# A change to a kernel

A Trainium2 kernel in raw Bass. Each change is traced through the code before it is run; then its result is given, and at the end why.

## The inputs

From the reference program:

~~~python
D_MODEL = 1024
BATCH = 1
SEQ = 512
DEPTH = 2
GRID_W = 64
CTX_LEN = 256
HEAD_DIM = 128
A_Q_HEADS = 4
A_KV_HEADS = 2
B_Q_HEADS = 4
B_KV_HEADS = 2
A_GROUP = A_Q_HEADS // A_KV_HEADS
B_GROUP = B_Q_HEADS // B_KV_HEADS
A_QW = A_Q_HEADS * HEAD_DIM
A_KVW = A_KV_HEADS * HEAD_DIM
B_QW = B_Q_HEADS * HEAD_DIM
B_KVW = B_KV_HEADS * HEAD_DIM
ATTN_SECTIONS = (A_QW, A_KVW, A_KVW, B_QW, B_KVW, B_KVW)
ATTN_IN = A_QW + 2 * A_KVW + B_QW + 2 * B_KVW
ATTN_MIX = A_QW + B_QW
ATTN_SCALE = HEAD_DIM ** -0.5
Q_BLOCK = 128
WINDOW = 128
ROPE_THETA = 10000.0
ROPE_AXIS_DIM = HEAD_DIM // 2
GLA_HEADS = 4
GLA_KEY_DIM = D_MODEL // 2
GLA_VAL_DIM = D_MODEL
GLA_DK = GLA_KEY_DIM // GLA_HEADS
GLA_DV = GLA_VAL_DIM // GLA_HEADS
GLA_IN = 2 * GLA_KEY_DIM + 2 * GLA_VAL_DIM
GLA_GATE_RANK = 16
GLA_GATE_NORM = 16.0
GLA_CHUNK = 64
D_FF = 2816
CONV_W = 3
N_ATTN_LAYERS = (DEPTH + 1) // 2
N_GLA_LAYERS = DEPTH // 2
DEEPNORM_ALPHA = (2 * DEPTH) ** 0.25
EPS = 1e-6
def setup_inputs(seed: int = 0) -> dict:
    key = jax.random.key(seed)
    ks = jax.random.split(key, 23)
    def nrm(k, shape, scale):
        return jax.random.normal(k, shape, jnp.float32) * scale
    d, f = D_MODEL, D_FF
    na, ng = N_ATTN_LAYERS, N_GLA_LAYERS
    return {
        'x': nrm(ks[0], (BATCH, SEQ, d), 1.0),
        'c': nrm(ks[1], (BATCH, d), 1.0),
        'ctx': nrm(ks[2], (BATCH, CTX_LEN, d), 1.0),
        'c_ctx': nrm(ks[3], (d,), 1.0),
        'ada_w': nrm(ks[4], (DEPTH, d, 6 * d), 0.5 * d ** -0.5),
        'ada_b': nrm(ks[5], (DEPTH, 6 * d), 0.01),
        'ln_g': 1.0 + nrm(ks[6], (DEPTH, 2, d), 0.02),
        'ln_b': nrm(ks[7], (DEPTH, 2, d), 0.02),
        'ffn_w_up': nrm(ks[8], (DEPTH, d, 2 * f), d ** -0.5),
        'ffn_conv_w': nrm(ks[9], (DEPTH, CONV_W, 2 * f), CONV_W ** -0.5),
        'ffn_conv_b': nrm(ks[10], (DEPTH, 2 * f), 0.01),
        'ffn_w_down': nrm(ks[11], (DEPTH, f, d), DEEPNORM_BETA * f ** -0.5),
        'attn_w_in': nrm(ks[12], (na, d, ATTN_IN), d ** -0.5),
        'attn_q_norm': 1.0 + nrm(ks[13], (na, HEAD_DIM), 0.02),
        'attn_k_norm': 1.0 + nrm(ks[14], (na, HEAD_DIM), 0.02),
        'attn_sink': nrm(ks[15], (na, B_Q_HEADS), 0.5),
        'attn_w_out': nrm(ks[16], (na, ATTN_MIX, d), DEEPNORM_BETA * ATTN_MIX ** -0.5),
        'gla_w_in': nrm(ks[17], (ng, d, GLA_IN), d ** -0.5),
        'gla_w_a1': nrm(ks[18], (ng, 2, d, GLA_GATE_RANK), d ** -0.5),
        'gla_w_a2': nrm(ks[19], (ng, 2, GLA_GATE_RANK, GLA_KEY_DIM), GLA_GATE_RANK ** -0.5),
        'gla_b_a': 1.0 + nrm(ks[20], (ng, 2, GLA_KEY_DIM), 0.5),
        'gla_head_norm': 1.0 + nrm(ks[21], (ng, GLA_DV), 0.02),
        'gla_w_out': nrm(ks[22], (ng, GLA_VAL_DIM, d), DEEPNORM_BETA * GLA_VAL_DIM ** -0.5),
    }
def setup_inputs(seed=0):
    import zlib
    import numpy as np
    out = dict(_drawn_inputs(seed))
    spreads = {}
    factors = {'ctx': 4.134,
     'c_ctx': 3.07,
     'ada_b': 8.0,
     'ffn_conv_b': 25.443,
     'attn_q_norm': 8.0,
     'attn_k_norm': 8.0,
     'attn_sink': 64.0,
     'gla_w_a1': 3.751,
     'gla_w_a2': 3.864,
     'gla_b_a': 3.005,
     'gla_head_norm': 46.752}
    for name, (base, spread) in spreads.items():
        noise = np.random.default_rng([zlib.crc32(name.encode()), seed]).standard_normal(out[name].shape)
        drawn = base * np.exp(spread * noise) if base else spread * noise
        out[name] = jnp.asarray(drawn.astype(out[name].dtype))
    for name, factor in factors.items():
        out[name] = (out[name] * factor).astype(out[name].dtype)
    return out
~~~

## The kernel

This version passes the check below. Parts that the changes do not touch are left out, as marked.

~~~python
from contextlib import ExitStack, nullcontext
import concourse.bass as bass
from concourse import mybir
FP32 = mybir.dt.float32
FP32R = mybir.dt.float32r
ALU = mybir.AluOpType
ACT = mybir.ActivationFunctionType
AX = mybir.AxisListType
P = 128
D_MODEL = 1024
KT = D_MODEL // P
LAT = 512
CTX = 256
TOK = LAT + CTX
GRID_W = 64
HEAD_DIM = 128
# ... lines 17 to 20 left out
FT = D_FF // P
FF_GROUPS = (8, 8, 6)
CONV_W = 3
# ... lines 24 to 32 left out
ATTN_COLS = [0, 1, 2, 3, 4, 5, 8, 9, 10, 11, 12, 13, 6, 7, 14, 15]
# ... lines 34 to 45 left out
ADA_TILES = 48
SH1, SC1, G1, SH2, SC2, G2 = range(0, ADA_TILES, KT)
FIRST_PAIRS = [(first + 2 * m) // 2 for m in range(KT // 2) for first in (SH1, SC1)]
# ... lines 49 to 51 left out
VEC = {}
# ... lines 53 to 57 left out
class Order:
    def __init__(self, engine, sem):
        self.engine, self.sem, self.n, self.extra = engine, sem, 0, 0
    def mark(self, instruction):
        instruction.then_inc(self.sem, 1)
        self.n += 1
        return self.n + self.extra
    def wait(self, value=None):
        self.engine.wait_ge(self.sem, self.n + self.extra if value is None else value)
# ... lines 67 to 71 left out
def trunk(nc, x_in, vec_in, rep_in, slabs_in, first_in, ada_in, rope_in, band_in, eye_in, a2_in, level_in, out):
    ctx = ExitStack()
    with ctx:
# ... lines 75 to 83 left out
        h_res = place("h_res", [KT, TOK])
        x_at = top[0]
        x_hi = place("x_hi", [KT, TOK], FP32R)
        x_lo = place("x_lo", [KT, TOK], FP32R)
# ... lines 88 to 95 left out
        ada_w = [place(f"ada_w{j}", [2, KT * P]) for j in range(2)]
# ... lines 97 to 99 left out
        mods = place("mods", [2, ADA_TILES, 2])
        cond = place("cond", [KT, 2])
        cond_rep_at = top[0]
        cond_rep = place("cond_rep", [2, KT * P])
        mean_w = place("mean_w", [1])
        ones = place("ones", [1])
        ada_raw = place("ada_raw", [2, 2, 2])
# ... lines 107 to 113 left out
        def scratch(at, *shapes, dtype=FP32):
            got = []
# ... lines 116 to 149 left out
        both_b = nc.alloc_sbuf_tensor_at("both_b", [P, 2, LAT], FP32, offset=raw_at + 3 * 4 * KT * P)
        k_tok = nc.alloc_sbuf_tensor_at("k_tok", [P, 5, P], FP32, offset=raw_at)
        [level_f], _ = scratch(gla_at, ("level_f", [2 * GLA_LEVELS, P]))
        [chunk_sum, decay], _ = scratch(sums_at, ("chunk_sum", [2, GLA_HEADS, 6]), ("decay", [2, GLA_HEADS, 6]))
        [o_hi2, o_lo2], at = scratch(x_at, ("o_hi2", [KT, LAT]), ("o_lo2", [KT, LAT]), dtype=FP32R)
# ... lines 155 to 161 stand in the diff
                 "probs_done", "turned", "turn_copied", "pv_done", "pv_copied", "o_hi", "residual", "summed",
                 "stat_done", "h_ready", "mod_f", "x_hi_done", "centred", "std_done", "lin_done", "silu_done",
                 "acc_free", "hid_split", "a2_in", "level_in", "level_done", "low_done", "logit_done",
                 "abs_done", "log_done", "ld_done", "diff_done", "fade_done", "both_done", "gram_done",
                 "level_used", "q_diff", "q_exp", "q_done", "k_diff", "k_exp", "k_done", "k_turned",
# ... lines 167 to 170 left out
        sem = {n: ctx.enter_context(nc.semaphore(n)) for n in names}
        raw_in = [ctx.enter_context(nc.semaphore(f"raw_in{j}")) for j in range(4)]
        ada_in_sem = [ctx.enter_context(nc.semaphore(f"ada_in{j}")) for j in range(2)]
        x_loaded = [ctx.enter_context(nc.semaphore(f"x_loaded{j}")) for j in range(KT // 2)]
# ... lines 175 to 180 left out
        def tile_of(n, tokens):
            return h_res[:, bass.ds(n, 1), 0:tokens].rearrange("p a b -> p (a b)")
        def square(h):
            return square_a[:, h % 3, :]
        def col(name, k=0, n=1):
            return vec[:, bass.ds(VEC[name] + k, n)]
        HALVES = ((0, LAT), (LAT, TOK))
        LEVELS = 1 + 2 * GLA_LEVELS
        SCAN = ((4, 5, 0, 1, 2), (5, 4, 3, 2, 1))
        STATE = ((3, 0, 1, 2, 3), (0, 3, 2, 1, 0))
        def state(z, c):
            return h_res[:, 4 * z + c, LAT:TOK]
        def ada_bank(buffer):
            return pm[2][:, 512 * (buffer % 2):512 * (buffer % 2) + 4]
        def spread_r(a, b):
            return pm[2][:, a:b]
        def spread_m(a, b):
            return pm[3][:, a:b]
        def state_sum(j):
            return (pm[1][:, 256 * j:256 * (j + 1)] if j < 4 else pm[3][:, 0:256])
        def both(m):
            return both_a[:, 0, :] if m % 3 == 2 else both_b[:, m % 3, :]
        def level_bank(n):
            return pm[0][:, 512 * (n % 2):512 * (n % 2) + LAT]
        def segments(b, z, h, src=None):
            m = 1 << b
            v = (cum[:, z, h, 0:LAT] if src is None else src).rearrange("p (n t) -> p n t", t=2 * m)
            mid = m - 1 if z == 0 else m
            return v[:, :, 0:m], v[:, :, m:2 * m], v[:, :, mid:mid + 1].to_broadcast([P, LAT // (2 * m), m])
        def chunks(v):
            return v.rearrange("p (n t) -> p n t", t=GLA_CHUNK)
# ... lines 212 to 218 stand in the diff
                sp.dma_start(raw[slot][:, :], slabs_in[s]).then_inc(raw_in[slot], 16)
            def ada_load(n, slot, taken=None):
                sp.wait_ge(sem["ada_taken"], n - 1 if taken is None else taken)
                sp.dma_start(ada_w[slot][:, :, :].rearrange("p a b -> p (a b)"), ada_in[n]).then_inc(ada_in_sem[slot], 16)
            for m in range(KT // 2):
                for j in (2 * m + 1, 2 * m):
                    sp.dma_start(ada_w[j][:, :, :].rearrange("p a b -> p (a b)"), (first_in[m] if j % 2 == 0 else ada_in[FIRST_PAIRS[j]])).then_inc(
# ... lines 226 to 232 stand in the diff
            for n in range(2):
                ada_load(8 + n, n)
            with sp.Fori(2, 4) as i:
                for u in range(4):
                    slab_load(4 * i + u, u)
                    if u % 2 == 0:
                        ada_load(2 * i + 6 + u // 2, u // 2)
            for u in range(4):
                slab_load(16 + u, u)
            sp.dma_start(eye[:, :], eye_in).then_inc(sem["const_in"], 16)
            sp.dma_start(band[:, :], band_in).then_inc(sem["const_in"], 16)
            for n in range(14, 16):
                ada_load(n, n % 2)
            for u in range(2):
                slab_load(20 + u, u)
# ... lines 248 to 263 left out
            sp.wait_ge(sem["ada_taken"], ADA_TILES)
            sp.dma_start(a2[0:2 * GLA_RANK, :, :], a2_in).then_inc(sem["a2_in"], 16)
# ... lines 266 to 268 left out
            sp.wait_ge(sem["v_copied"], TOK // P + 8)
            sp.dma_start(level_f[:, :, :], level_in).then_inc(sem["level_in"], 16)
            for u in range(3):
                slab_load(4 * 29 + u, u)
            sp.wait_ge(sem["gram_done"], LEVELS * GLA_HEADS)
            slab_load(4 * 29 + 3, 3)
            sp.wait_ge(sem["s_prod"], 2 * GLA_HEADS)
# ... lines 276 to 279 left out
            for n in range(KT):
                sp.wait_ge(sem["h_ready"], 3 * KT + n + 1)
                sp.dma_start(out[:, n, :], h_res[:, n, 0:LAT]).then_inc(sem["out_done"], 16)
            sp.wait_ge(sem["out_done"], 16 * KT)
        @block.tensor
        def _(pe):
            def slab(base, i, u, hi, lo, tokens, tiles=KT, ready=None, value=0):
                s = base + u + i * 4
                slot, out_p = (base + u) % 2, pm[(base + u) % 2]
                pe.wait_ge(sem["split_lo"], s + 1)
                if not (isinstance(s, int) and s < 2):
                    pe.wait_ge(sem["psum_free"], s - 1)
# ... lines 292 to 300 left out
                last.then_inc(sem["slab_done"], 1)
            def first_slabs(base, hi, lo, tokens, tiles, before=None):
                for n, (k, ready, value) in enumerate(tiles):
                    if before is not None:
                        before(n)
                    if n == 0:
                        pe.wait_ge(sem["split_lo"], base + 2)
                        if base > 0:
                            pe.wait_ge(sem["psum_free"], base)
                    pe.wait_ge(ready, value)
                    ks = slice(k * P, (k + 1) * P)
                    for slot in (base % 2, (base + 1) % 2):
# ... lines 313 to 317 left out
                        if n == KT - 1:
                            last.then_inc(sem["slab_done"], 1)
            def modulated(count):
                return [(k, sem["x_ready"], KT * count + k + 1) for k in range(KT)]
            def spread(dst, per_token):
                return pe.matmul(dst, per_token.to_broadcast([P, P]), eye[:, :], start=True, stop=True)
            def stats(c, tokens=TOK):
# ... lines 325 to 327 left out
                    for t in range(tokens // P):
                        last = pe.matmul(pm[2][:, 6 * j + t:6 * j + t + 1], part[:, t * P:(t + 1) * P], mean_w[:, 0:1],
                                         start=True, stop=True)
                last.then_inc(sem["stat_done"], 1)
                for j, ready, where in ((0, sem["mean_done"], spread_m), (2, sem["r_done"], spread_r)):
                    pe.wait_ge(ready, c + 1)
# ... lines 334 to 350 stand in the diff
                        if m < KT // 2:
                            first_shift(m)
            first_slabs(0, x_hi, x_lo, TOK, modulated(0), before=first_pairs)
            def head_squares(h):
                pe.wait_ge(sem["squared"], h + 1)
                for t in range(TOK // P):
                    last = pe.matmul(pm[3][:, 6 * h + t:6 * h + t + 1], square(h)[:, t * P:(t + 1) * P], ones[:, 0:1],
                                     start=True, stop=True)
                last.then_inc(sem["ssq_done"], 1)
            for s in range(2, 8):
                slab(0, 0, s, x_hi, x_lo, TOK)
                head_squares(s - 2)
            with pe.Fori(2, 4) as i:
                for u in range(4):
                    slab(0, i, u, x_hi, x_lo, TOK)
            pe.wait_ge(sem["const_in"], 48)
            pe.wait_ge(sem["psum_free"], N_ATTN_IN)
# ... lines 368 to 471 left out
                    pe.wait_ge(sem["psum_free"], s_v + u + 1 + 4 * i)
# ... lines 473 to 485 left out
            pe.wait_ge(sem["psum_free"], S_GLA_OUT)
# ... lines 487 to 578 left out
        def _(act):
            order = Order(act, sem["act_seq"])
            def split(s, slot):
                act.wait_ge(raw_in[slot % 4], 16 * (s // 4 + 1) if isinstance(s, int) else s)
                act.activation(w_hi[slot % 2][:, :], raw[slot % 4][:, :], ACT.Copy).then_inc(sem["split_hi"], 1)
            def step(base, i, u, evacuate, first=False):
                s = base + u + 4 * i
                act.wait_ge(sem["slab_done"], s + 1)
# ... lines 587 to 589 left out
                if not (isinstance(s, int) and s + 2 >= N_SLABS):
                    act.wait_ge(raw_in[nxt % 4], 16 * (nxt // 4 + 1) + 16 * i)
                    act.activation(w_hi[nxt % 2][:, :], raw[nxt % 4][:, :], ACT.Copy).then_inc(sem["split_hi"], 1)
                if not first:
                    evacuate(s, i, u, pm[(base + u) % 2])
# ... lines 595 to 602 stand in the diff
                    last = act.activation(mod_t[:, n % 4, a:b], h_res[:, n, a:b], ACT.Identity,
                                          bias=shift[:, n, c:c + 1], scale=scale[:, n, c:c + 1])
                last.then_inc(sem["mod_f"], 1)
            def high_part(n, first, tokens):
# ... lines 607 to 616 stand in the diff
                for u in range(4):
                    step(0, i, u, copy_qkv)
            act.wait_ge(sem["ssq_done"], 6)
            act.wait_ge(sem["roped"], 12)
            act.activation(head_r[:, :, :].rearrange("p a b -> p (a b)"), pm[3][:, 0:36], ACT.Sqrt, bias=col("eps"),
                           scale=1.0 / HEAD_DIM).then_inc(sem["std_done"], 1)
# ... lines 623 to 629 left out
            def out_hi(n):
                u = UNITS[n]
                act.wait_ge(sem["pv_done"], n + 1)
                act.activation(x_hi[:, u["out"], u["q0"]:u["q0"] + P], pm[n % 4][:, TOK:TOK + P], ACT.Copy).then_inc(
                    sem["o_hi"], 1)
            def exponentiate(n):
# ... lines 636 to 641 left out
                act.activation(probs[:, n % 2, 0:width], pm[n % 4][:, 0:width], ACT.Exp, bias=r[:, 1:2],
                               scale=unit_scale(u), accum_out=r[:, 2:3]).then_inc(sem["exp_done"], 1)
                if u["sink"] is not None:
                    act.activation(r[:, 3:4], col("sink", u["sink"]), ACT.Exp, bias=r[:, 1:2], scale=-1.0).then_inc(
# ... lines 646 to 655 left out
            def residual_phase(base, layer, part, tokens, norm=None):
                act.wait_ge(sem["ada_taken"], 12 if base == S_ATTN_OUT else 24 * (layer + 1))
                def evacuate(s, i, u, src):
# ... lines 659 to 663 left out
                    for c, (a, b) in enumerate(halves):
                        last = act.activation(tmp[:, u % 2, a:b], src[:, a:b], ACT.Copy,
                                              scale=mods[:, layer, bass.ds(part + n, 1), c])
                    last.then_inc(sem["psum_free"], 1)
# ... lines 668 to 681 left out
            def norm_phase(c, tokens):
                act.wait_ge(sem["var_done"], c + 1)
                n = tokens // P
                act.activation(small[:, 2, 0:n], small[:, 1, 0:n], ACT.Sqrt, bias=col("eps")).then_inc(sem["std2"], 1)
                if c == 3:
                    for n in range(KT):
                        act.wait_ge(sem["centred"], KT * c + n + 1)
                        act.activation(h_res[:, n, 0:tokens], h_res[:, n, 0:tokens], ACT.Identity, bias=col("ln_b", KT * c + n),
                                       scale=col("ln_g", KT * c + n)).then_inc(sem["h_ready"], 1)
# ... lines 691 to 699 left out
            def ffn(base, layer, tokens):
                s0 = base
                done = FT * layer
                for g, tiles in enumerate(FF_GROUPS):
                    with act.Fori(0, tiles // 2) as i:
                        for u in range(4):
                            def evacuate(s, i, u, src):
# ... lines 707 to 711 left out
                                act.activation(acc[:, 0:tokens], src[:, 0:tokens], ACT.Identity,
                                               bias=vec[:, bass.ds(VEC["conv_b"] + 2 * FT * layer + tile, 1)],
                                               scale=vec[:, bass.ds(VEC["conv_w"] + 2 * FT * (CONV_W * layer + 1) + tile, 1)]
                                               ).then_inc(sem["lin_done"], 1)
                                if u % 2 == 1:
                                    act.wait_ge(sem["psum_free"], s)
                                    act.activation(acc_g[:, 0:tokens], acc_g[:, 0:tokens], ACT.Silu).then_inc(
# ... lines 719 to 729 left out
            def take_low(s, i, u, src):
                act.activation(low[0:2 * GLA_RANK, :], src[0:2 * GLA_RANK, 0:TOK], ACT.Copy).then_inc(sem["psum_free"], 1)
                act.wait_ge(sem["psum_free"], s + 1)
                act.sem_inc(sem["low_done"], 1)
            def take_key(s, i, u, src):
                act.activation(gla_k[:, u - 1, :], src[:, 0:TOK], ACT.Copy).then_inc(sem["psum_free"], 1)
# ... lines 736 to 757 left out
                    act.activation(v_turn[:, u % 2, :], src[:, 0:TOK], ACT.Copy).then_inc(sem["psum_free"], 1)
# ... lines 759 to 768 left out
            def take_query(s, i, u, src):
                act.activation(gla_q[:, u, :], src[:, 0:LAT], ACT.Copy, scale=P ** -0.5).then_inc(sem["psum_free"], 1)
            def take_gate(s, i, u, src):
                act.activation(gla_g[:, bass.ds(4 * i + u, 1), :], src[:, 0:LAT].rearrange("p (a b) -> p a b", a=1),
                               ACT.Silu).then_inc(sem["psum_free"], 1)
# ... lines 774 to 779 left out
            act.activation(decay[:, :, :, :].rearrange("p a b c -> p (a b c)"),
                           chunk_sum[:, :, :, :].rearrange("p a b c -> p (a b c)"), ACT.Exp, scale=INV).then_inc(
                sem["decay_done"], 1)
            act.wait_ge(sem["slab_done"], S_GLA_OUT)
            def key_decay(q):
                h = q // 2
                if q % 2 == 0:
                    act.wait_ge(sem["k_diff"], h + 1)
                    src = k_out[:, :]
                else:
                    act.wait_ge(sem["k_turned"], q)
                    src = cum[:, 1, h, :]
                act.activation(k_out[:, :], src, ACT.Exp, scale=INV).then_inc(sem["k_exp"], 1)
            def copy_keys(q):
                act.wait_ge(sem["k_turned"], q + 1)
                if q == 0:
                    act.wait_ge(sem["split_lo"], S_GLA_OUT)
# ... lines 797 to 800 left out
            def query_decay(h):
                act.wait_ge(sem["q_diff"], h + 1)
                act.activation(q_in[0][:, :], cum[:, 0, h, 0:LAT], ACT.Exp, scale=INV)
                act.activation(q_in[1][:, :], q_in[1][:, :], ACT.Exp, scale=INV).then_inc(sem["q_exp"], 1)
            def diagonal(h):
# ... lines 806 to 811 left out
                act.activation(pairs[:, h % 2, :], level_bank(n), ACT.Copy, scale=2.0).then_inc(sem["level_used"], 1)
# ... lines 813 to 818 left out
            def output_std(h):
                act.wait_ge(sem["o_ssq"], h + 1)
                act.activation(small[:, 2, 0:4], pm[1][:, 512:516], ACT.Sqrt, bias=col("eps"), scale=1.0 / (2 * P)).then_inc(
# ... lines 822 to 832 left out
            for h in range(GLA_HEADS):
                for lv in range(LEVELS - 1):
                    m = (LEVELS - 1) * h + lv
                    act.wait_ge(sem["diff_done"], m + 1)
                    act.activation(fade[:, m % 4, :], fade[:, m % 4, :], ACT.Exp, scale=INV).then_inc(sem["fade_done"], 1)
# ... lines 838 to 865 left out
        def _(dve):
            order = Order(dve, sem["dve_seq"])
            def rest(s, nxt, i=0):
                dve.wait_ge(sem["split_hi"], s + 1)
                dve.tensor_tensor(w_lo[nxt % 2][:, :], raw[nxt % 4][:, :], w_hi[nxt % 2][:, :].bitcast(FP32),
                                  ALU.subtract).then_inc(sem["split_lo"], 1)
            def step(base, i, u, evacuate=None, first=False):
# ... lines 873 to 875 left out
                if not (isinstance(s, int) and s + 2 >= N_SLABS):
                    rest(s + 2, base + u + 2)
                if evacuate is not None and not first:
                    evacuate(s, i, u, pm[(base + u) % 2])
            dve.memset(mean_w[:, :], 1.0 / D_MODEL).then_inc(sem["ones_done"], 1)
            dve.memset(ones[:, :], 1.0).then_inc(sem["ones_done"], 1)
            dve.memset(acc_g[:, 0:1], 0.0).then_inc(sem["acc_free"], 1)
            def row_dots(weights, to, junk):
                for half in range(2):
                    w = weights[:, half, :]
                    if half == 1:
                        order.wait(junk_written)
                    junk_written = order.mark(dve.tensor_tensor_reduce(
                        junk[:, :], w, cond_rep[:, 0, :], 1.0, 0.0, ALU.mult, ALU.add, to[:, half, 0:1]))
# ... lines 890 to 899 stand in the diff
                row_dots(ada_w[buffer], ada_raw[:, buffer, :, :], junk)
                take_pair(2 * n, ada_raw[:, buffer, :, :])
# ... lines 902 to 931 stand in the diff
                dve.wait_ge(sem["psum_free"], h + 1)
                if h >= 2:
                    dve.wait_ge(sem["roped"], h - 1)
                if h < 6:
                    g = col("q_norm") if h < N_HEADS else col("k_norm")
                    dve.scalar_tensor_tensor(rope_s[0:64, b, :], z[64:128, :], g[64:128, :], rope[64:128, 1, :],
                                             ALU.mult, ALU.mult)
                    dve.scalar_tensor_tensor(rope_s[64:128, b, :], z[0:64, :], g[0:64, :], rope[0:64, 1, :],
                                             ALU.mult, ALU.mult)
                    dve.scalar_tensor_tensor(rope_c[:, b, :], z, g, rope[:, 0, :], ALU.mult, ALU.mult).then_inc(
                        sem["rope_p"], 1)
                    dve.wait_ge(sem["squared"], h + 1)
                    order.mark(dve.tensor_scalar(qkv[:, h, LAT:TOK], qkv[:, h, LAT:TOK], g, None, ALU.mult))
                else:
                    dve.tensor_tensor(rope_s[0:64, b, :], z[64:128, :], rope[64:128, 1, :], ALU.mult)
                    dve.tensor_tensor(rope_s[64:128, b, :], z[0:64, :], rope[0:64, 1, :], ALU.mult)
                    dve.tensor_tensor(rope_c[:, b, :], z, rope[:, 0, :], ALU.mult).then_inc(sem["rope_p"], 1)
                dve.wait_ge(sem["rope_p"], h + 1)
                dve.tensor_tensor(z, rope_c[:, b, :], rope_s[:, b, :], ALU.add).then_inc(sem["roped"], 1)
# ... lines 951 to 961 left out
            order.wait()
            dve.tensor_scalar(head_r[:, 0:N_HEADS, :], head_r[:, 0:N_HEADS, :], ATTN_SCALE, None, ALU.mult).then_inc(
                sem["rms_done"], 1)
            for h in range(N_KV):
# ... lines 966 to 969 left out
                dve.tensor_tensor(k, k, pm[2 + h][:, 0:TOK], ALU.mult).then_inc(sem["normed"], 1)
            def out_lo(n):
# ... lines 972 to 974 left out
                dve.tensor_tensor(x_lo[:, u["out"], dst], pm[n % 4][:, TOK:TOK + P], x_hi[:, u["out"], dst].bitcast(FP32),
                                  ALU.subtract).then_inc(sem["pv_copied"], 1)
# ... lines 977 to 981 left out
            def shift(n):
# ... lines 983 to 987 left out
                order.wait()
                if u["sink"] is None:
                    dve.tensor_scalar(r[:, 1:2], r[:, 0:1], unit_scale(u), -1.0, ALU.mult, ALU.mult).then_inc(
                        sem["shift_done"], 1)
                else:
                    dve.tensor_scalar(r[:, 1:2], r[:, 0:1], -ATTN_SCALE, col("sink", u["sink"]), ALU.mult, ALU.min).then_inc(
                        sem["shift_done"], 1)
            def normalise(n):
# ... lines 996 to 1000 left out
                if u["sink"] is not None:
                    dve.wait_ge(sem["exp_sink"], sum(x["sink"] is not None for x in UNITS[:n + 1]))
                    order.mark(dve.tensor_tensor(r[:, 5:6], r[:, 2:3], r[:, 3:4], ALU.add))
                    order.wait()
                    total = r[:, 5:6]
                order.mark(dve.reciprocal(r[:, 6:7], total))
                order.wait()
                dve.tensor_scalar(probs[:, n % 2, 0:width], probs[:, n % 2, 0:width], r[:, 6:7], None,
                                  ALU.mult).then_inc(sem["probs_done"], 1)
# ... lines 1010 to 1022 left out
            def residual_phase(base, tokens, scale, norm=None, beside=None, per=0):
                first = done[0]
                if norm is not None:
                    order.mark(dve.memset(sum1[:, 0:tokens], 0.0))
                    order.wait()
                def evacuate(s, i, u, src):
                    n = 4 * i + u
                    dve.wait_ge(sem["psum_free"], s + 1)
                    dve.scalar_tensor_tensor(tile_of(n, tokens), tile_of(n, tokens), scale,
                                             tmp[:, u % 2 if not isinstance(n, int) else n % 2, 0:tokens],
                                             ALU.mult, ALU.add).then_inc(sem["residual"], 1)
                    if norm is not None:
# ... lines 1035 to 1037 left out
                        dve.tensor_tensor(sum1[:, 0:tokens], sum1[:, 0:tokens], tile_of(n, tokens), ALU.add).then_inc(
# ... lines 1039 to 1057 left out
            def fuse(c):
                g, b = col("ln_g", KT * c, KT), col("ln_b", KT * c, KT)
                layer, scale, shift_ = ((0, SC2, SH2), (1, SC1, SH1), (1, SC2, SH2))[c]
                dve.wait_ge(sem["ada_taken"], (20, 48, 48)[c])
# ... lines 1062 to 1096 left out
                    dve.wait_ge(sem["mod_f"], KT * (c + 1) + n + 1)
# ... lines 1098 to 1135 left out
                                last.then_inc(sem["psum_free"], 1)
                                if u % 2 == 1:
                                    dve.wait_ge(sem["psum_free"], s + 1)
# ... lines 1139 to 1162 left out
            def decays(j):
# ... lines 1164 to 1168 left out
                order.wait()
                dve.wait_ge(sem["log_done"], j + 1)
                order.mark(dve.tensor_tensor(clipped[:, :], clipped[:, :], soft[:, j % 2, :], ALU.subtract))
                order.wait()
                order.mark(dve.tensor_tensor_scan(cum[:, z, h, :], restart[:, :], clipped[:, :], 0.0, ALU.mult, ALU.add))
                order.wait()
                last = dve.tensor_copy(chunk_sum[:, z, h, :].unsqueeze(2), chunks(cum[:, z, h, :])[:, :, P - 1:P])
                if z == 1:
                    order.mark(last)
                    order.wait()
# ... lines 1179 to 1191 left out
            dve.wait_ge(sem["psum_free"], S_GLA_OUT)
# ... lines 1193 to 1199 left out
            def level_diff(m):
# ... lines 1201 to 1208 left out
                dve.tensor_tensor(to_right, right, mid, ALU.subtract).then_inc(sem["diff_done"], 1)
            def key_diff(h):
                if h >= 1:
                    dve.wait_ge(sem["k_turned"], 2 * h)
                dve.tensor_tensor(chunks(k_out[:, :]), totals(0, h, 6), chunks(cum[:, 0, h, :]), ALU.subtract).then_inc(
                    sem["k_diff"], 1)
            def scan(q):
# ... lines 1216 to 1219 left out
                for j in range(5):
                    n = 5 * q + j
                    dst, src = state(z, STATE[z][j]), state_sum(j)
                    if j == 0:
                        dve.tensor_copy(dst, src).then_inc(sem["s_done"], 1)
                    else:
                        dve.wait_ge(sem["s_done"], n)
                        c = SCAN[z][j]
                        dve.scalar_tensor_tensor(dst, state(z, STATE[z][j - 1]), decay[:, z, h, c:c + 1], src,
                                                 ALU.mult, ALU.add).then_inc(sem["s_done"], 1)
            def query_diff(h):
                if h >= 1:
                    dve.wait_ge(sem["o_done"], h)
                dve.tensor_tensor(chunks(q_in[1][:, :]), totals(1, h, 4), chunks(cum[:, 1, h, 0:LAT]), ALU.subtract).then_inc(
# ... lines 1234 to 1237 left out
            def scale_output(h):
                dve.wait_ge(sem["o_r_copied"], h + 1)
                for vt in range(2):
                    dve.scalar_tensor_tensor(o_buf[:, vt, :], pm[3][:, 512 * vt:512 * (vt + 1)], col("head_norm", vt),
                                             o_r[:, :], ALU.mult, ALU.mult).then_inc(sem["o_scaled"], 1)
            def output_low(h):
                for vt in range(2):
                    dve.wait_ge(sem["o_hi_done"], 2 * h + vt + 1)
                    dve.tensor_tensor(o_lo2[:, 2 * h + vt, :], o_buf[:, vt, :], o_hi2[:, 2 * h + vt, :].bitcast(FP32),
                                      ALU.subtract).then_inc(sem["o_ready"], 1)
# ... lines 1248 to 1278 left out
            norm_phase(3, LAT)
        @block.gpsimd
        def _(pool):
            order = Order(pool, sem["pool_seq"])
            def low_part(first, tokens):
                for n in range(KT):
# ... lines 1285 to 1291 stand in the diff
                    if s >= 3:
                        pool.wait_ge(sem["ssq_done"], s - 2)
                    pool.tensor_tensor(square(s), qkv[:, s, :], qkv[:, s, :], ALU.mult).then_inc(sem["squared"], 1)
            def sums_phase(c, tokens):
                order.mark(pool.memset(sum2[:, 0:tokens], 0.0))
                order.wait()
                for n in range(KT):
# ... lines 1299 to 1301 left out
                    pool.tensor_tensor(sum2[:, 0:tokens], sum2[:, 0:tokens], sq_t[:, n % 2, 0:tokens],
                                       ALU.add).then_inc(sem["summed"], 1)
# ... lines 1304 to 1308 left out
            pool.wait_ge(sem["psum_free"], S_GLA_OUT)
            def fade_keys(q):
                pool.wait_ge(sem["k_exp"], q + 1)
                pool.tensor_tensor(k_out[:, :], k_out[:, :], gla_k[:, q // 2, :], ALU.mult).then_inc(sem["k_done"], 1)
# ... lines 1313 to 1317 left out
            def gate_output(h):
                for vt in range(2):
                    pool.wait_ge(sem["o_scaled"], 2 * h + vt + 1)
                    pool.tensor_tensor(o_buf[:, vt, :], o_buf[:, vt, :], gla_g[:, 2 * h + vt, :], ALU.mult).then_inc(
# ... lines 1322 to 1375 left out
def _slabs(attn_w_in, attn_w_out, gla_w_in, gla_w_a1, gla_w_out, ffn_w_up, ffn_w_down):
# ... lines 1377 to 1382 left out
    def ffn(layer):
        got, first = [], 0
# ... lines 1385 to 1390 left out
    got = [cut(attn_w_in[0], n) for n in ATTN_COLS] + [cut(attn_w_out[0], n) for n in range(KT)] + ffn(0)
# ... lines 1392 to 1397 left out
def kernel(x, c, ctx, c_ctx, ada_w, ada_b, ln_g, ln_b, ffn_w_up, ffn_conv_w, ffn_conv_b, ffn_w_down,
# ... lines 1399 to 1408 left out
    got = run_bass_kernel_spmd(nc, [arrays], core_ids=[0]).results[0]["out"]
    return np.ascontiguousarray(np.asarray(got).transpose(2, 1, 0).reshape(1, LAT, D_MODEL))
# ... lines 1411 to 1414 left out
def _arrays(np, x, c, ctx, c_ctx, ada_w, ada_b, ln_g, ln_b, ffn_w_up, ffn_conv_w, ffn_conv_b, ffn_w_down,
            attn_w_in, attn_q_norm, attn_k_norm, attn_sink, attn_w_out,
            gla_w_in, gla_w_a1, gla_w_a2, gla_b_a, gla_head_norm, gla_w_out):
    tokens = np.concatenate([x[0], ctx[0]], axis=0)
    cond = np.stack([_columns(c[0]), _columns(c_ctx)], axis=-1).reshape(P, 2 * KT)
    vec = np.concatenate([
        cond, _columns(ada_b), _columns(ln_g), _columns(ln_b), _columns(ffn_conv_w), _columns(ffn_conv_b),
        _columns(attn_q_norm), _columns(attn_k_norm), np.broadcast_to(attn_sink, (P, N_HEADS)),
        _columns(gla_b_a), _columns(gla_head_norm), np.full((P, 1), EPS, np.float32)], axis=1)
# ... lines 1424 to 1430 stand in the diff
    t = np.arange(LAT)
    freq = np.power(np.float32(ROPE_THETA), -np.arange(HEAD_DIM // 4, dtype=np.float32) * 2.0 / (HEAD_DIM // 2))
    freq = freq.astype(np.float32)
    angle = np.concatenate([(t // GRID_W).astype(np.float32)[:, None] * freq,
                            (t % GRID_W).astype(np.float32)[:, None] * freq], axis=-1).T
    rope = np.stack([np.concatenate([np.cos(angle)] * 2), np.concatenate([np.sin(angle), -np.sin(angle)])], axis=1)
    q, k = np.arange(P)[:, None], np.arange(3 * P)[None, :] - P
    band = np.where(np.abs(k - q) <= WINDOW, 0.0, MASKED)
    first, second = np.arange(P)[:, None], np.arange(P)[None, :]
# ... lines 1440 to 1450 left out
~~~

## The check

Each version is built for the chip and then run in the instruction-level simulator with its race detector on. The run must end, and the outputs must be finite and agree with the reference within bounds. A version can fail by a data race, a semaphore race, a deadlock, NaN or inf, wrong values, a read of memory that it has not written, or a refusal by the build. The simulator fills memory that was never written with NaN and refuses most reads of bytes that still belong to an earlier tile. The race detector takes semaphore waits and drains, with what follows from them, as order. Queue order serves between TensorE's matmuls and transposes, except in the row-tile case below; on another engine it does not order a compute instruction's write after an earlier compute instruction's read, whatever the distance. It also counts as data races, when nothing orders them, two engines on one PSUM bank and 32-partition quadrant, reads included; two matmuls from different row tiles of one tiling mode into one bank and quadrant; and two Pool instructions in which different Q7 cores both read or both write the same 16 partitions, the cores being counted from each operand's start partition. A wait on an engine's compute instruction covers its earlier compute instructions. Most reads of SBUF or PSUM bytes last written under another tensor's name are refused, padding included.

## Change 1, to the kernel above

~~~diff
--- before.py
+++ after.py
@@ -155,7 +155,7 @@
         [pairs, fade, both_a, o_r], _ = scratch(
             at, ("pairs", [2, LAT]), ("fade", [4, LAT]), ("both_a", [1, LAT]), ("o_r", [LAT]))
         pm = [ctx.enter_context(nc.psum_tensor(f"pm{j}", [P, 1024], FP32)) for j in range(4)]
-        names = ["split_hi", "split_lo", "slab_done", "psum_free", "ada_done", "ada_taken", "rep_in", "rep_done",
+        names = ["split_hi", "split_lo", "slab_done", "psum_free", "ada_done", "ada_taken", "rep_in", "rep_done", "rep_spread",
                  "vec_in", "const_in", "cond_done", "ones_done", "x_ready",
                  "hid_ready", "act_seq", "dve_seq", "pool_seq", "out_done", "ssq_done", "squared", "normed",
                  "roped", "rope_p", "v_turned", "v_copied", "score_done", "shift_done", "exp_done",
@@ -212,7 +212,7 @@
         @block.sync
         def _(sp):
             sp.dma_start(vec[:, :], vec_in).then_inc(sem["vec_in"], 16)
-            sp.dma_start(cond_rep[:, :, :], rep_in).then_inc(sem["rep_in"], 16)
+            sp.dma_start(cond_rep[0:1, :, :], rep_in).then_inc(sem["rep_in"], 16)
             def slab_load(s, slot):
                 if not (isinstance(s, int) and s < 4):
                     sp.wait_ge(sem["split_lo"], s - 3)
@@ -226,7 +226,11 @@
                         ada_first[j], 16)
                     if j % 2 == 1:
                         sp.dma_start(h_res[:, 2 * m:2 * m + 2, :], x_in[:, 2 * m:2 * m + 2, :]).then_inc(x_loaded[m], 16)
-                slab_load(m, m)
+                if m == 0:
+                    slab_load(0, 0)
+                    slab_load(1, 1)
+            slab_load(2, 2)
+            slab_load(3, 3)
             sp.dma_start(rope[:, :, :], rope_in).then_inc(sem["const_in"], 16)
             for u in range(4):
                 slab_load(4 + u, u)
@@ -334,17 +338,24 @@
                     for t in range(tokens // P):
                         last = spread(where(t * P, (t + 1) * P), small[:, j, t:t + 1])
                     last.then_inc(sem["spread"], 1)
+            pe.wait_ge(sem["ones_done"], 2)
+            pe.wait_ge(sem["rep_in"], 16)
+            for c in range(2):
+                for a in (0, 512):
+                    last = pe.matmul(pm[c][:, a:a + 512], ones[0:1, 0:1].to_broadcast([1, P]), cond_rep[0:1, c, a:a + 512],
+                                     start=True, stop=True)
+                last.then_inc(sem["rep_spread"], 1)
             pe.wait_ge(sem["cond_done"], 1)
             def first_shift(m):
                 pe.wait_ge(ada_first[2 * m], 16)
                 if m >= 2:
-                    pe.wait_ge(sem["ada_taken"], 2 * m - 3)
+                    pe.wait_ge(sem["ada_taken"], 2 * m - 2)
                 for half in range(2):
                     for k in range(KT):
                         last = pe.matmul(ada_bank(m)[:, 2 * half:2 * half + 2],
                                          ada_w[2 * m][:, half, k * P:(k + 1) * P],
                                          cond[:, k, :], start=(k == 0), stop=(k == KT - 1))
-                last.then_inc(sem["ada_done"], 1)
+                    last.then_inc(sem["ada_done"], 1)
             def first_pairs(k):
                 if k % 2 == 0:
                     for m in ((0, 1) if k == 0 else (k // 2 + 1,)):
@@ -595,8 +606,11 @@
             act.wait_ge(sem["vec_in"], 16)
             act.activation(cond[:, :, :].rearrange("p a b -> p (a b)"), col("cond", 0, 2 * KT), ACT.Silu).then_inc(
                 sem["cond_done"], 1)
-            act.wait_ge(sem["rep_in"], 16)
-            act.activation(cond_rep[:, :, :], cond_rep[:, :, :], ACT.Silu).then_inc(sem["rep_done"], 1)
+            for c in range(2):
+                act.wait_ge(sem["rep_spread"], c + 1)
+                act.activation(cond_rep[:, c, :], pm[c][:, :], ACT.Silu).then_inc(sem["rep_done"], 1)
+            for s in range(2):
+                split(s, s)
             def modulate(n, first, tokens, scale, shift):
                 act.wait_ge(sem["x_ready"], first + n - 3)
                 for c, (a, b) in enumerate(HALVES if tokens == TOK else HALVES[:1]):
@@ -607,10 +621,15 @@
                 act.wait_ge(sem["mod_f"], first + n + 1)
                 act.activation(x_hi[:, n, 0:tokens], mod_t[:, n % 4, 0:tokens], ACT.Copy).then_inc(sem["x_hi_done"], 1)
             for n in range(KT):
+                act.wait_ge(sem["ada_taken"], n + 1)
+                act.wait_ge(x_loaded[n // 2], 16)
+                if n >= 4:
+                    act.wait_ge(sem["x_ready"], n - 3)
+                for c, (a, b) in enumerate(HALVES):
+                    last = act.activation(mod_t[:, n % 4, a:b], h_res[:, n, a:b], ACT.Identity,
+                                          bias=mods[:, 0, SH1 + n, c:c + 1], scale=mods[:, 0, SC1 + n, c:c + 1])
+                last.then_inc(sem["mod_f"], 1)
                 high_part(n, 0, TOK)
-                if n == 1:
-                    for s in range(2):
-                        split(s, s)
             def copy_qkv(s, i, u, src):
                 act.activation(qkv[:, s, :], src[:, 0:TOK], ACT.Copy).then_inc(sem["psum_free"], 1)
             with act.Fori(0, 4) as i:
@@ -890,10 +909,10 @@
                     last = dve.tensor_tensor_reduce(w, w, cond_rep[:, 1, :], 1.0, 0.0, ALU.mult, ALU.add, to[:, half, 1:2])
                 order.mark(last)
                 order.wait()
-            def take_pair(tile, src, scale=False):
+            def take_pair(tile, src):
                 got = mods[:, :, :, :].rearrange("p l n c -> p (l n) c")[:, bass.ds(tile, 2), :]
                 bias = col("ada_b", tile, 2).unsqueeze(2).to_broadcast([P, 2, 2])
-                dve.scalar_tensor_tensor(got, src, 1.0 if scale else 0.0, bias, ALU.add, ALU.add).then_inc(
+                dve.tensor_tensor(got, src, bias, ALU.add).then_inc(
                     sem["ada_taken"], 1)
             def ada_pair(n, buffer, count, junk):
                 dve.wait_ge(ada_in_sem[buffer], 16 * count)
@@ -902,30 +921,40 @@
             dve.wait_ge(sem["vec_in"], 16)
             dve.tensor_scalar(col("sink", 0, N_HEADS), col("sink", 0, N_HEADS), -1.0, None, ALU.mult).then_inc(
                 sem["sink_done"], 1)
-            dve.wait_ge(sem["cond_done"], 1)
-            dve.wait_ge(sem["rep_done"], 1)
-            for n in range(KT):
-                m = n // 2
-                if n % 2 == 0:
+            dve.wait_ge(sem["rep_done"], 2)
+            def first_scale(m, half):
+                w, to = ada_w[2 * m + 1][:, half, :], ada_raw[:, m % 2, half, :]
+                if half == 0:
                     dve.wait_ge(ada_first[2 * m + 1], 16)
-                    row_dots(ada_w[2 * m + 1], ada_raw[:, m % 2, :, :], junk_a)
-                    if m == 1:
-                        for s in range(2):
-                            rest(s, s)
-                    dve.wait_ge(sem["ada_done"], m + 1)
-                    take_pair(2 * FIRST_PAIRS[n], ada_bank(m).rearrange("p (a b) -> p a b", b=2))
-                else:
-                    take_pair(2 * FIRST_PAIRS[n], ada_raw[:, m % 2, :, :], scale=True)
-                if n % 2 == 1:
-                    dve.wait_ge(sem["ada_taken"], n + 1)
-                    dve.wait_ge(x_loaded[n // 2], 16)
-                    for m in (n - 1, n):
-                        if m >= 4:
-                            dve.wait_ge(sem["x_ready"], m - 3)
-                        for c, (a, b) in enumerate(HALVES):
-                            last = dve.tensor_scalar(mod_t[:, m % 4, a:b], h_res[:, m, a:b], mods[:, 0, SC1 + m, c:c + 1],
-                                                     mods[:, 0, SH1 + m, c:c + 1], ALU.mult, ALU.add)
-                        last.then_inc(sem["mod_f"], 1)
+                if m > 0 or half == 1:
+                    order.wait()
+                order.mark(dve.tensor_tensor_reduce(junk_a[:, :], w, cond_rep[:, 0, :], 1.0, 0.0, ALU.mult, ALU.add,
+                                                    to[:, 0:1]))
+                order.mark(dve.tensor_tensor_reduce(w, w, cond_rep[:, 1, :], 1.0, 0.0, ALU.mult, ALU.add, to[:, 1:2]))
+            def take_first(n):
+                m, half = n // 2, n % 2
+                order.wait()
+                dve.wait_ge(sem["ada_done"], n + 1)
+                dve.tensor_scalar(mods[:, 0, SH1 + n, :], ada_bank(m)[:, 2 * half:2 * half + 2], col("ada_b", SH1 + n),
+                                  None, ALU.add)
+                dve.tensor_scalar(mods[:, 0, SC1 + n, :], ada_raw[:, m % 2, half, :], col("ada_b", SC1 + n), 1.0,
+                                  ALU.add, ALU.add).then_inc(sem["ada_taken"], 1)
+            def first_low(n):
+                dve.wait_ge(sem["x_hi_done"], n + 1)
+                dve.tensor_tensor(x_lo[:, n, :], mod_t[:, n % 4, :], x_hi[:, n, :].bitcast(FP32),
+                                  ALU.subtract).then_inc(sem["x_ready"], 1)
+            for m in range(KT // 2):
+                for half in range(2):
+                    first_scale(m, half)
+                    if m > 0:
+                        first_low(2 * m - 2 + half)
+                if m == 0:
+                    for s in range(2):
+                        rest(s, s)
+                for half in range(2):
+                    take_first(2 * m + half)
+            for half in range(2):
+                first_low(KT - 2 + half)
             def rotate(h):
                 z = qkv[:, h, 0:LAT]
                 b = h % 2
@@ -1285,7 +1314,6 @@
                     pool.wait_ge(sem["x_hi_done"], first + n + 1)
                     pool.tensor_tensor(x_lo[:, n, 0:tokens], mod_t[:, n % 4, 0:tokens], x_hi[:, n, 0:tokens].bitcast(FP32),
                                        ALU.subtract).then_inc(sem["x_ready"], 1)
-            low_part(0, TOK)
             for s in range(N_ATTN_IN):
                 if s < 6:
                     pool.wait_ge(sem["psum_free"], s + 1)
@@ -1424,7 +1452,7 @@
     ada = ada_w.reshape(2, D_MODEL, ADA_TILES // 2, 2, P).transpose(0, 2, 4, 3, 1).reshape(ADA_TILES, P, 2 * KT * P)
     first_ada = ada_w[0].reshape(KT, P, ADA_TILES // 2, 2, P).transpose(2, 1, 3, 0, 4).reshape(
         ADA_TILES // 2, P, 2 * KT * P)[0:KT // 2]
-    cond_rep = np.broadcast_to(np.stack([c[0], c_ctx]), (P, 2, D_MODEL))
+    cond_rep = np.stack([c[0], c_ctx]).reshape(1, 2, D_MODEL)
     a2 = np.zeros((2 * GLA_RANK, 2, GLA_HEADS * P), np.float32)
     for z in range(2):
         a2[z * GLA_RANK:(z + 1) * GLA_RANK, z] = gla_w_a2[0, z]
~~~

### Trace

1. Hunks in order.
- Names: adds the semaphore `rep_spread`.
- SP: `rep_in` now lands in `cond_rep[0:1, :, :]`. Slabs 0 and 1 load after pair 0, slabs 2 and 3 after all pairs.
- PE: K=1 matmuls spread `cond_rep` row 0 into `pm[0]` and `pm[1]`. `first_shift` waits `ada_taken` 2m-2, and `ada_done` now goes up per half.
- ACT: Silu from `pm[c]` into `cond_rep[:, c, :]`, early splits, and the modulate of the first phase.
- DVE: `take_pair` loses its scale. `first_scale`, `take_first` and `first_low` replace the old loop; they touch `ada_raw`, `mods`, `ada_bank` (`pm[2]`) and `x_lo`.
- Pool: `low_part(0, TOK)` is removed.
- Host: `cond_rep` has shape [1, 2, 1024].

2. Spread of the condition. PE waits `ones_done` 2 (both memsets done, so `ones[0:1, 0:1]` is written) and `rep_in` 16 (row 0 is written). Each matmul output is 512 fp32, exactly one bank; `pm[c]` has two. The operands are one partition each and start at partition 0. The sum over K=1 with 1.0 gives the row on all 128 partitions. The declared shape of the DRAM input is in lines left out.

3. Does ACT overwrite `cond_rep` while PE reads it? ACT writes index c=0 after `rep_spread` 1, when PE may still be reading index 1, which is other bytes. For c=1 it waits for 2. In PSUM, ACT reads `pm[0]` while PE writes `pm[1]`, which are different banks. This part is ordered by `act.wait_ge(sem["rep_spread"], c + 1)`.

4. `first_slabs(0, ...)` later writes `pm[0]` and `pm[1]`. Could ACT's Silu still be reading them? PE first waits `split_lo` 2. DVE's `rest` gives that after `split_hi` 2, which ACT increments after both Silus. The chain holds.

5. SP and cycles. Slabs 0 to 3 have no wait.
- PE shifts m=0 and m=1 need only `cond_done` and loads.
- DVE m=0: `first_scale`, then `rest` (needs `split_hi`, given by ACT before its modulate loop), then takes 0 and 1 (`ada_done` 1 and 2).
- PE m=2 waits `ada_taken` 2, and m=3 waits 4.
- DVE m=1: `first_low(0)` and `first_low(1)` need `x_hi_done` 1 and 2, and ACT gives those from `ada_taken` 1 and 2.
- Last trip, m=3: lows 4 and 5 need `x_hi_done` 6, ACT needs `ada_taken` 6 (given at m=2) and `x_ready` 2. Takes 6 and 7 follow, then lows 6 and 7. No cycle is found.

6. Reuse of an ada bank. `ada_bank(m)` is bank m%2 of `pm[2]`. PE for m=2 overwrites the bank of m=0; its last reader is take n=1, which makes `ada_taken` 2, and the wait is 2*2-2 = 2. For m=3 the wait is 4, after take n=3. Reuse between pairs is covered.

7. Inside one pair, what does each half promise? PE for m=0:
- half 0: 8 matmuls into `ada_bank(0)[:, 0:2]`, `ada_done` becomes 1;
- half 1: 8 matmuls into `ada_bank(0)[:, 2:4]`, `ada_done` becomes 2.
Nothing stands between the halves on PE.

DVE for m=0 runs `take_first(0)`: `dve.wait_ge(sem["ada_done"], n + 1)` is a wait for 1, then `dve.tensor_scalar(mods[:, 0, SH1 + n, :], ada_bank(m)[:, 2 * half:2 * half + 2], ...)` reads columns 0:2 of that bank. The half 1 matmuls write columns 2:4 of the same 2 KiB bank on the same partitions. The columns are disjoint, but the PSUM page of the Trainium skill states that TensorE writing and VectorE reading one bank and quadrant collide whatever the address.

8. Does another edge order half 1 before that read? DVE's earlier waits are `vec_in` (a DMA), `rep_done` 2 (rests on PE's spread matmuls, before any shift), `ada_first[1]` (a DMA), its own `order` and `split_hi` (ACT, from raw loads and the Silus). None rests on half 1. In the other direction, PE's half 1 waits for nothing from DVE. So both orders are allowed.

9. Other trips. m=1: take n=2 waits `ada_done` 3, while half 1 of m=1 writes the same bank 1 before reaching 4. The intervening `first_low` waits rest on ACT and `ada_taken` of m=0, not on this half. m=3: take n=6 waits 7 with half 1 running up to 8. Every even take has the same gap. Odd takes wait for the whole pair and have none. Before the change the single increment stood after both halves, so the take waited for all 16 matmuls.

10. Remaining DVE hazards. `ada_raw[:, 0]` is read at takes 0 and 1 and rewritten in `first_scale(2, 0)`. The `order.wait()` before it covers marks of `first_scale(1, ...)`, which come after those takes, so it is ordered. `junk_a` rewrites also have an `order.wait()`.
The pair of reduces in `first_scale` reads `w` and then writes `w` in place with no wait between. By the check's statement about a write after an earlier read this too is suspect, and would be the same kind of fault. The old `row_dots` has the same adjacency, so it tells nothing about this change.

11. `mod_t` slot n%4: ACT for n=4 waits `x_ready` 1, from `first_low(0)`, which itself followed `x_hi_done` 1. Both readers are finished. `mods` SH1+n is written before the SC1+n instruction that increments `ada_taken`, so ACT's wait covers both. Values: shift = product + bias, scale = product + bias + 1, as intended. `x_ready` still reaches 8 without Pool, so PE's counts hold.

12. Buffer reloads: `ada_load(8, 0)` waits `ada_taken` 7, and `ada_load(9, 1)` waits 8. Buffer 0 was last read by the m=0 shift and buffer 1 by `first_scale(0, 1)`, both long covered.

13. Weighing. Values, progress and initialisation all come out right. The one firm fault is the even take reading `ada_bank(m)` after only half 0, while half 1's matmuls into the same bank and quadrants are unordered with it. It exists for every m and is met first at m=0. The forecast is a reported PSUM bank conflict, a data race.

Verdict before the run: it fails with a data race (chance of passing: 5 in 100).

### Result

The version failed with a data race.

~~~text
PsumBankConflict: PSUM bank conflict (core 0): DVE READ(pm2) and the earlier PE WRITE(pm2) both use PSUM bank 4, partitions 0-31, and nothing orders them: the earlier instruction is PE instruction #20 and engine DVE is only synchronized with PE instructions through #12.
Prior Instruction I-546 :  PE Matmult out=[dt.float32@pm2_set+2:[[1024, 128], [1, 2]]] in=[dt.float32@cond_72_set+14:[[16, 128], [1, 2]], dt.float32@ada_w0_62_set+1920:[[2048, 128], [1, 128]]] start_tensor_calc=False stop_tensor_calc=True tile_size=(128, 128) tile_position=(0, 0)  update:S[ada_done]++1
Current Instruction I-9107 : DVE TensorScalarPtr wait:S[ada_done]>=1 out=[dt.float32@mods_71_set:[[192, 128], [1, 2]]] in=[dt.float32@pm2_set:[[1024, 128], [1, 2]], dt.float32@vec_70_set+16:[[545, 128], [1, 1]]] op0=AluOpType.add reverse0=False op1=AluOpType.bypass reverse1=False apply_transpose=False is_tensor_scalar_addr=False is_scalar_tensor_tensor=False is_tensor_tensor_scan=False negate_second_output=False 
~~~

## Why change 1 failed

Another version passed the same check. Against the failing version:

~~~diff
--- before.py
+++ after.py
@@ -190,8 +190,8 @@
         STATE = ((3, 0, 1, 2, 3), (0, 3, 2, 1, 0))
         def state(z, c):
             return h_res[:, 4 * z + c, LAT:TOK]
-        def ada_bank(buffer):
-            return pm[2][:, 512 * (buffer % 2):512 * (buffer % 2) + 4]
+        def ada_bank(tile):
+            return pm[2 + tile % 4 // 2][:, 512 * (tile % 2):512 * (tile % 2) + 2]
         def spread_r(a, b):
             return pm[2][:, a:b]
         def spread_m(a, b):
@@ -348,11 +348,11 @@
             pe.wait_ge(sem["cond_done"], 1)
             def first_shift(m):
                 pe.wait_ge(ada_first[2 * m], 16)
-                if m >= 2:
-                    pe.wait_ge(sem["ada_taken"], 2 * m - 2)
                 for half in range(2):
+                    if m >= 2:
+                        pe.wait_ge(sem["ada_taken"], 2 * m + half - 3)
                     for k in range(KT):
-                        last = pe.matmul(ada_bank(m)[:, 2 * half:2 * half + 2],
+                        last = pe.matmul(ada_bank(2 * m + half),
                                          ada_w[2 * m][:, half, k * P:(k + 1) * P],
                                          cond[:, k, :], start=(k == 0), stop=(k == KT - 1))
                     last.then_inc(sem["ada_done"], 1)
@@ -935,7 +935,7 @@
                 m, half = n // 2, n % 2
                 order.wait()
                 dve.wait_ge(sem["ada_done"], n + 1)
-                dve.tensor_scalar(mods[:, 0, SH1 + n, :], ada_bank(m)[:, 2 * half:2 * half + 2], col("ada_b", SH1 + n),
+                dve.tensor_scalar(mods[:, 0, SH1 + n, :], ada_bank(n), col("ada_b", SH1 + n),
                                   None, ALU.add)
                 dve.tensor_scalar(mods[:, 0, SC1 + n, :], ada_raw[:, m % 2, half, :], col("ada_b", SC1 + n), 1.0,
                                   ALU.add, ALU.add).then_inc(sem["ada_taken"], 1)
~~~

In the failing version `last.then_inc(sem["ada_done"], 1)` stands inside `for half in range(2)`, while both halves still share `ada_bank(m)`, four columns of one bank. On PE, four spread matmuls come first, then eight for half 0: that is #12, which raises `ada_done` to 1. Half 1 runs through #20 and writes columns 2:4. DVE's `take_first(0)` waits only `ada_done` >= 1 and reads columns 0:2 of `pm2` bank 4. This matches the message, which names #20 and "only synchronized with PE instructions through #12". No other DVE wait rests on half 1.

The rule comes from the stated check, the message and the PSUM page: two engines on one bank and 32-partition quadrant collide, whatever the columns.

The repair gives each half its own bank: tiles 0 and 1 take the two banks of `pm[2]`, tiles 2 and 3 those of `pm[3]`. Tile 4 reuses tile 0's bank after `2 * m + half - 3`, which is `ada_taken` 1; tile 7 waits 4. This cures the race. The kernel before the change was protected by its single increment after both halves.

A chip would be harmed if the accesses overlap: the PSUM page gives `PSUM_COLLISION` and mostly wrong data for a colliding read.

The trace in hindsight. The forecast was right, and steps 7 and 8 decided it. Step 5 is false in "PE shifts m=0 and m=1 need only `cond_done` and loads": the PE queue also passes `pe.wait_ge(sem["ones_done"], 2)`, set by DVE memsets, before them. It also omits PE's `x_ready` waits between the later shifts: `x_ready` 2 before shift m=2 and 4 before m=3. Both come from `first_low` calls placed before the takes that need those shifts, so its no-cycle finding stands, and the passing run agrees.

Step 10's doubt about the in-place reduce on `w` is settled for the check: the passing version keeps those lines and no race is reported. For the chip it stays open. Step 2 left the DRAM declaration unseen; the passing run settles it for the check.

To carry over. When a semaphore increment moves from the end of a PSUM group to each part of it, check that no part still to be written shares a bank and quadrant with the part now read; disjoint columns do not separate them.
